# A change to a kernel

A Trainium2 kernel in raw Bass for eight cores. Each change is traced through the code before it is run; then its result is given, and at the end why.

## The inputs

From the reference program:

~~~python
D_MODEL = 1024
BATCH = 4
SEQ = 4096
DEPTH = 1
GRID_W = 64
NA_HEADS = 8
NA_HEAD_DIM = 64
NA_WIDTH = NA_HEADS * NA_HEAD_DIM
NA_WIN_ROWS = 8
NA_WIN_COLS = 16
F_GROUPS = 4
F_GROUP_DIM = 128
F_WIDTH = F_GROUPS * F_GROUP_DIM
MEM_TOKENS = 256
MEM_HEADS = 4
MEM_HEAD_DIM = 128
MEM_WIDTH = MEM_HEADS * MEM_HEAD_DIM
N_BRANCHES = 3
D_FF = 4 * D_MODEL
IN_WIDTH = 3 * NA_WIDTH + F_WIDTH + MEM_WIDTH + N_BRANCHES * D_MODEL
EPS = 1e-6
NEG_INF = -1e30
def setup_inputs(seed: int = 0) -> dict:
    key = jax.random.key(seed)
    ks = jax.random.split(key, 20)
    f32 = jnp.float32
    def w(k, shape, fan_in):
        return jax.random.normal(k, shape, f32) * (fan_in ** -0.5)
    def gain(k, n):
        return 1.0 + 0.02 * jax.random.normal(k, (n,), f32)
    return {
        "x": jax.random.normal(ks[0], (BATCH, SEQ, D_MODEL), f32),
        "mem": jax.random.normal(ks[1], (BATCH, MEM_TOKENS, D_MODEL), f32),
        "norm1_g": gain(ks[2], D_MODEL),
        "w_in": w(ks[3], (D_MODEL, IN_WIDTH), D_MODEL),
        "b_gate": 0.01 * jax.random.normal(ks[4], (N_BRANCHES * D_MODEL,), f32),
        "na_q_g": gain(ks[5], NA_HEAD_DIM),
        "na_k_g": gain(ks[6], NA_HEAD_DIM),
        "na_rpb": 0.1 * jax.random.normal(ks[7], (NA_HEADS, 2 * NA_WIN_ROWS - 1, 2 * NA_WIN_COLS - 1), f32),
        "w_na_o": w(ks[8], (NA_WIDTH, D_MODEL), NA_WIDTH),
        "w_f": w(ks[9], (F_WIDTH, D_MODEL), F_WIDTH),
        "mem_norm_g": gain(ks[10], D_MODEL),
        "w_mem_kv": w(ks[11], (D_MODEL, 2 * MEM_WIDTH), D_MODEL),
        "mem_q_g": gain(ks[12], MEM_HEAD_DIM),
        "mem_k_g": gain(ks[13], MEM_HEAD_DIM),
        "w_mem_o": w(ks[14], (MEM_WIDTH, D_MODEL), MEM_WIDTH),
        "w_out": w(ks[15], (D_MODEL, D_MODEL), D_MODEL),
        "norm2_g": gain(ks[16], D_MODEL),
        "w_ff1": w(ks[17], (D_MODEL, D_FF), D_MODEL),
        "w_ff2": w(ks[18], (D_FF, D_MODEL), D_FF),
    }
~~~

## The kernel

This version passes the check below. Parts that the changes do not touch are left out, as marked.

~~~python
from contextlib import ExitStack
import numpy as np
import ml_dtypes
import concourse.bass as bass
import concourse.mybir as mybir
from concourse.bass_utils import run_bass_kernel_spmd
F32 = mybir.dt.float32
BF16 = mybir.dt.bfloat16
AF = mybir.ActivationFunctionType
ALU = mybir.AluOpType
EPS = 1e-6
NEG = -1e30
D = 1024
SEQ = 4096
NOWN = 2048
NFR = 18
NA_NCH = 13
def na_band(tl):
    if tl < 2:
        return 0, 4, 4 * tl
    return tl - 2, 5, 8
V_G1, V_G2, V_GM, V_BG, V_QG, V_KG, V_MQG, V_MKG = 0, 8, 16, 24, 48, 49, 50, 51
NVEC = 64
NBLK = 17
MEM_BLK = 5
def _mixed(*lists):
    return [it for its in zip(*lists) for it in its]
def _tb(kind, tb):
    return [(kind, tb, hp) for hp in range(4)]
def _vt(t0, n=4):
    return [("v", t, 0) for t in range(t0, t0 + n)]
ITEMS = (_vt(0) + _tb("k", 0) + _tb("q", 0) + _mixed(_vt(4), _tb("k", 1), _tb("q", 1))
         + [("mk", 0, 0), ("mv", 0, 0), ("mk", 0, 2), ("mv", 1, 0)] + _mixed(_vt(8), _tb("k", 2), _tb("q", 2))
         + _mixed(_tb("q", 3)[:3], _tb("k", 3)[:3], _vt(12, 3)) + [("q", 3, 3), ("k", 3, 3), ("k", 4, 0), ("v", 15, 0), ("k", 4, 2)]
         + _vt(16, 2))
NORMED = [i for i, it in enumerate(ITEMS) if it[0] in ("k", "q", "mk")]
UNIT = {i: u for u, i in enumerate(NORMED)}
NU1 = len(NORMED)
LAST_MEM = ITEMS.index(("mv", 1, 0))
LAST_Q = ITEMS.index(("q", 3, 3))
SLOTS = [("f", i) for i in range(30)] + [("q", 0), ("f", 30), ("q", 1), ("f", 31)]
SUMS_AFTER = {0: 1, 5: 2, 9: 3, 13: 4, 17: 5, 21: 6, 24: 7, 26: 8, 28: 9, 31: 10, 34: 11, 37: 12, 40: 13, 43: 14, 46: 15, 49: 16}
SQ_AFTER = {3: 2, 7: 3, 10: 4, **{i: n + 1 for i, n in SUMS_AFTER.items() if 4 <= n < NBLK - 1}}
CAST_AFTER = {1: 1, 6: 2}
WU_AFTER, QZ_AFTER = (34, 41), 53
def h_block(n):
    return n if n < MEM_BLK else n - 1
def is_pair(it):
    return it[0] == "mk" or (it[0] == "k" and it[1] == 4)
BIAS_AT = len(ITEMS) - 4
def blocks_needed(it):
    kind, a, b = it
    if kind in ("mk", "mv"):
        return MEM_BLK + 1
    last = a // 2 if kind == "v" else min(2 * a + 1, 8)
    return (last if last < MEM_BLK else last + 1) + 1
SB = [0]
for _n in range(64):
    SB.append(SB[-1] + (na_band(_n % 16)[1] + 1) // 2)
SCORE_BANKS, OUT_BANKS = (0, 1, 2, 7), (3, 4)
H0, H1 = slice(0, 64), slice(64, 128)
HT_OFF = 0
R1_OFF = 32768
KT_OFF, VA_OFF, QT_OFF = R1_OFF, R1_OFF + 9216, R1_OFF + 18576
KM_OFF, VM_OFF = R1_OFF + 26768, R1_OFF + 27792
W0 = R1_OFF + 28816
ARENA = W0 + 43008
def build():
    nc = bass.Bass("TRN2", target_bir_lowering=False)
    def dram(n, s, d, kind="ExternalInput"):
        return nc.dram_tensor(n, s, d, kind=kind).ap()
    xt_d = dram("xT", [16, 128, 2048], F32)
    memt_d = dram("memT", [128, 2048], F32)
    wqkv_d = dram("w_qkv", [3, 128, 8, 512], F32)
    wu_d = dram("w_u", [128, 8, 512], F32)
    wmq_d = dram("w_mq", [128, 8, 512], F32)
    wg_d = dram("w_gate", [8, 128, 4096], F32)
# ... lines 78 to 82 left out
    vecs_d = dram("vecs", [128, NVEC], F32)
    nab_d = dram("nabias", [4, 128, 2 * NA_NCH, 128], F32)
    tab_d = dram("ftab", [128, 32, 128], BF16)
    cst_d = dram("consts", [128, 4, 128], BF16)
    cwf_d = dram("wftab", [128, 11, 128], BF16)
    xsc_d = dram("xscratch", [64, 2, 32, 512], BF16, kind="Internal")
    y = dram("y", [4, 128, 8, 512], F32, kind="ExternalOutput")
    def wview(w):
        return w.rearrange("(k p) c -> p k c", p=128)
    st = ExitStack()
    with st:
        def sb(n, s, d):
            return st.enter_context(nc.sbuf_tensor(n, s, d))
        def sem(n):
            return st.enter_context(nc.semaphore(n))
        ar = sb("arena", [128, ARENA], BF16)
        def reg(off, n):
            return ar[:, off:off + n]
        def regf(off, n):
            return ar[:, off:off + 2 * n].bitcast(F32)
        cst = sb("cst", [128, 4, 128], BF16)
        vec = sb("vec", [128, NVEC], F32)
# ... lines 105 to 107 left out
        ps = [st.enter_context(nc.psum_tensor("ps%d" % i, [128, 512], F32)) for i in range(8)]
        psb = [p[:].bitcast(BF16) for p in ps]
        ident, blk64, ones, row_dft = cst[:, 0, :], cst[:, 1, :], cst[:, 2, :], cst[:, 3, :]
        HT = reg(HT_OFF, 32768).rearrange("p (k t) -> p k t", k=8)
        KT = reg(KT_OFF, 9216).rearrange("p (h t) -> p h t", h=4)
        Va = reg(VA_OFF, NFR * 520).rearrange("p (f h e) -> p f h e", f=NFR, h=8)
        QT = reg(QT_OFF, 8192).rearrange("p (h t) -> p h t", h=4)
        kmT = reg(KM_OFF, 1024).rearrange("p (h t) -> p h t", h=4)
        vm = reg(VM_OFF, 1024).rearrange("p (c d) -> p c d", c=2)
        xb = [regf(W0 + 4096 * i, 2048) for i in range(3)]
        sq = [reg(W0 + 12288 + 2048 * i, 2048) for i in range(2)]
# ... lines 119 to 123 left out
        wqkv = [reg(W0 + 30720 + 4096 * i, 4096).rearrange("p (k c) -> p k c", k=8) for i in range(3)]
# ... lines 125 to 135 left out
        XT = upper.rearrange("p k (j e) -> p k j e", j=4)
# ... lines 137 to 144 left out
        Z = reg(W0 + 16384, 8192).rearrange("p (m t) -> p m t", m=4)
# ... lines 146 to 150 left out
        cwf = reg(R1_OFF + 16384, 11 * 128).rearrange("p (n c) -> p n c", n=11)
# ... lines 152 to 160 left out
        w2s = [reg(o + 4096, 4096).rearrange("p (k c) -> p k c", k=4) for o in ffw]
        aTs = [upper[:, 4 * i:4 * i + 4, :] for i in range(2)]
        WORDER = ((2, 0), (1, 1), (0, 0))
        wst = [regf(o, 4096).rearrange("p (k c) -> p k c", k=8) for o in (W0 + 22528, QT_OFF)]
        def h_rows(k, r0, n):
            return HT[:, k, r0 * 64:(r0 + n) * 64]
        d_cst = sem("d_cst")
        d_x = [sem("d_x%d" % i) for i in range(3)]
        d_xa = sem("d_xa")
        d_wa, d_wb = [sem("d_wa%d" % i) for i in range(3)], [sem("d_wb%d" % i) for i in range(3)]
        v_cw, a_cw = sem("v_cw"), sem("a_cw")
        d_wkv, d_wu = sem("d_wkv"), sem("d_wu")
        a_warm = sem("a_warm")
        v_vec2, v_one = sem("v_vec2"), sem("v_one")
        a_sq, p_ss, a_ln, a_rs, v_h = sem("a_sq"), sem("p_ss"), sem("a_ln"), sem("a_rs"), sem("v_h")
        p_it, v_it = sem("p_it"), sem("v_it")
# ... lines 177 to 179 left out
        p_s, a_e, v_pm, p_o = sem("p_s"), sem("a_e"), sem("v_pm"), sem("p_o")
# ... lines 181 to 188 left out
        d_wf, d_cwf, p_wf, v_wf = sem("d_wf"), sem("d_cwf"), sem("p_wf"), sem("v_wf")
# ... lines 190 to 196 left out
        FOLD = {0: [(0, 0), (1, 1)], 1: [(2, 2), (3, 3)], 2: [(0, 4), (1, 5), (2, 6), (3, 7)], 3: [(1, 8), (2, 9), (3, 10)]}
        FOLD_FIRST, FOLD_AT = {16: (1,), 18: (5,), 19: (7,)}, {15: (0,), 16: (2,), 17: (3, 4), 18: (6,)}
        FOLD_BANK = (5, 5, 5, 6, 5, 6, 5, 6)
        ZUSE = [(0, 0, "a"), (1, 0, "v"), (2, 64, "v"), (2, 0, "v"), (3, 64, "a")]
        RING = (0, 1, 5, 6, 2, 3, 7, 4)
        def z_bank(q):
            return ps[RING[q % 8]]
        def query_bank(i):
            return ps[i - 2 if i in (2, 3) else 5]
        def score_bank(m, c):
            return ps[(2, 7)[c] if m == 0 else c]
        BR = (0, 2, 1)
        def gate_banks(idx):
            return ps[RING[(2 * idx + 4) % 8]], ps[RING[(2 * idx + 5) % 8]]
        def z_taken(e, q):
            b, i = q // 5, q % 5
            if ZUSE[i][2] == "a":
                e.wait_ge(az, 2 * b + (1 if i == 0 else 2))
            else:
                e.wait_ge(vz, 3 * b + i)
        def sync_prog(e):
            def load_wa(n):
                wi, stage = WORDER[n]
                e.dma_start(out=wst[stage][:, 0:4, :], in_=wqkv_d[wi][:, 0:4, :]).then_inc(d_wa[wi], 16)
            def load_wb(n):
                wi, stage = WORDER[n]
                e.dma_start(out=wst[stage][:, 4:8, :], in_=wqkv_d[wi][:, 4:8, :]).then_inc(d_wb[wi], 16)
            def load_block(n):
                src = memt_d if n == MEM_BLK else xt_d[h_block(n)]
                e.dma_start(out=xb[n % 3], in_=src).then_inc(d_x[n % 3], 16)
            wv, wk, wq = (w for w, _ in WORDER)
            e.dma_start(out=xb[0][:, 0:1024], in_=xt_d[0][:, 0:1024]).then_inc(d_xa, 16)
            e.dma_start(out=xb[0][:, 1024:2048], in_=xt_d[0][:, 1024:2048]).then_inc(d_x[0], 16)
            e.wait_ge(d_xa, 16)
            load_wa(0)
            e.wait_ge(d_x[0], 16)
            load_wb(0)
            e.wait_ge(d_wa[wv], 16)
            load_block(1)
            e.wait_ge(d_wb[wv], 16)
            load_wa(1)
            e.wait_ge(d_x[1], 16)
            load_wb(1)
            e.wait_ge(d_wa[wk], 16)
            load_block(2)
            e.wait_ge(d_wb[wk], 16)
            e.wait_ge(v_cw, 1)
            e.wait_ge(a_cw, 1)
            load_wa(2)
            e.wait_ge(d_x[2], 16)
            load_wb(2)
            e.wait_ge(d_wa[wq], 16)
            for n in range(3, NBLK):
                e.wait_ge(v_h, 8 * (n - 2))
                load_block(n)
            e.wait_ge(p_it, len(ITEMS))
            e.dma_start(out=ftab, in_=tab_d).then_inc(d_tab, 16)
            for i in range(32):
                e.wait_ge(a_x, i + 1)
                for c2 in range(2):
                    e.dma_start(out=xsc_d[i + 32 * c2].rearrange("a j e -> (a j) e"), in_=Xr[i % 4][c2 * 64:(c2 + 1) * 64, :]).then_inc(d_xo[i % 4], 16)
            for s in range(4):
                e.wait_ge(d_xo[s], 32 * 8)
            e.wait_ge(p_u, 32)
            for a in range(2):
                e.dma_start(out=upper[a * 64:(a + 1) * 64], in_=xsc_d[:, a].rearrange("c (k j) e -> c k (j e)", k=8)).then_inc(d_xt, 16)
            e.wait_ge(p_o, 64)
            e.dma_start(out=cwf, in_=cwf_d).then_inc(d_cwf, 16)
            def load_x(tb):
                for h in range(2):
                    e.dma_start(out=x1[tb][:, :, h * 256:(h + 1) * 256], in_=xt_d[2 * tb + h].rearrange("p (k t) -> p k t", k=8)).then_inc(d_xr[tb], 16)
            e.wait_ge(v_mo, 16)
            load_x(0)
# ... lines 270 to 281 left out
        def gpsimd_prog(e):
            def square(i):
                if i == 0:
                    e.wait_ge(v_pm, 48)
                e.wait_ge(m_cp, i + 1)
                if i >= 2:
                    e.wait_ge(m_s, i - 1)
                e.tensor_tensor(out=msq[i % 2], in0=mtq[i % 3], in1=mtq[i % 3], op=ALU.mult).then_inc(m_sq, 1)
            e.wait_ge(v_cw, 3)
            e.wait_ge(a_cw, 3)
            e.dma_start(out=wkv, in_=wview(w_mem_kv)).then_inc(d_wkv, 16)
            e.wait_ge(p_it, LAST_MEM + 1)
            e.dma_start(out=wuf, in_=wu_d[:, 0:4, :]).then_inc(d_wu, 16)
            e.wait_ge(v_wu, 4)
            e.dma_start(out=wuf, in_=wu_d[:, 4:8, :]).then_inc(d_wu, 16)
            e.wait_ge(v_wu, 8)
            e.dma_start(out=nab[0], in_=nab_d[0]).then_inc(d_nab[0], 16)
            e.wait_ge(p_it, LAST_Q + 1)
            e.memset(qzf[0].bitcast(F32), 0.0).then_inc(g_qz, 1)
            e.wait_ge(p_it, len(ITEMS))
            e.memset(qzf[1].bitcast(F32), 0.0).then_inc(g_qz, 1)
            for hp in range(1, 4):
                if hp == 1:
                    e.wait_ge(v_it, len(ITEMS))
                    e.wait_ge(v_h, 8 * NBLK)
                else:
                    e.wait_ge(v_pm, 16 * (hp - 1))
# ... lines 309 to 311 left out
            for i in range(3):
                square(i)
            e.wait_ge(p_o, 64)
            e.dma_start(out=wf, in_=w_f.rearrange("(g p) c -> p g c", p=128)).then_inc(d_wf, 16)
            for dc in range(2):
# ... lines 317 to 336 left out
        def wait_bank_read(e, g):
            grp, i = g // 48, g % 48
            if i < 16:
                e.wait_ge(a_rl, 16 * grp + i + 1)
            else:
                e.wait_ge(v_f2, 32 * grp + i - 16 + 1)
        def ff_bank(g):
            return ps[RING[(g + 6) % 8]]
        def out_bank(w):
            return ps[RING[(4 + w % 6) % 8]]
        def sums_bank(tb):
            return ps[RING[2 + tb % 2]]
        def merged_mul(idx):
            return (idx // 3) * 5 + (1, 2, 4)[idx % 3]
        def tensor_prog(e):
            def token_sums(n):
                out = ps[7][:, (n % 2) * 256:(n % 2) * 256 + 256]
                if n == 0:
                    e.wait_ge(a_sq, 1)
                else:
                    e.wait_ge(a_sq, n + 2)
                if n >= 1:
                    e.wait_ge(a_ln, n)
                for k in range(8):
                    if n == 0 and k == 4:
                        e.wait_ge(a_sq, 2)
                    ins = e.matmul(out, lhsT=ones, rhs=sq[n % 2][:, k * 256:(k + 1) * 256], start=(k == 0), stop=(k == 7))
                ins.then_inc(p_ss, 1)
            def head_sums(i):
                u = UNIT[i]
                if u >= 2:
                    e.wait_ge(f_ln, u - 1)
                e.wait_ge(f_sq, u + 1)
                mat = ones if ITEMS[i][0] == "mk" else blk64
                e.matmul(ps[5 + u % 2][:], lhsT=mat, rhs=hsq[u % 2], start=True, stop=True).then_inc(f_s, 1)
            def project(i):
                kind, a, b = it = ITEMS[i]
                out = ps[i % 5][:]
                if i >= 5:
                    e.wait_ge(v_it, i - 4)
                if i > 0:
                    e.wait_ge(v_h, 8 * blocks_needed(it))
                if kind in ("mk", "mv"):
                    e.wait_ge(d_wkv, 16)
                else:
                    n = "vkq".index(kind) + 1
                    e.wait_ge(v_cw, n)
                    if i > 0:
                        e.wait_ge(a_cw, n)
                if is_pair(it):
                    for n in (b, b + 1):
                        half = out[:, (n - b) * 256:(n - b) * 256 + 256]
                        for k in range(8):
                            if kind == "mk":
                                ins = e.matmul(half, lhsT=wkv[:, k, n * 128:(n + 1) * 128], rhs=hm[:, k, :], start=(k == 0), stop=(k == 7))
                            else:
                                ins = e.matmul(half, lhsT=wqkv[1][:, k, n * 128:(n + 1) * 128], rhs=h_rows(k, 32, 4), start=(k == 0), stop=(k == 7))
                    ins.then_inc(p_it, 1)
                    return
                for k in range(8):
                    if i == 0:
                        e.wait_ge(v_h, k + 1)
                        if k == 4:
                            e.wait_ge(a_cw, 1)
                    if kind == "v":
                        ins = e.matmul(out, lhsT=h_rows(k, 2 * a, 2), rhs=wqkv[2][:, k, :], start=(k == 0), stop=(k == 7))
                    elif kind == "mv":
                        ins = e.matmul(out, lhsT=hm[:, k, a * 128:(a + 1) * 128], rhs=wkv[:, k, 512:1024], start=(k == 0), stop=(k == 7))
                    else:
                        w = wqkv["qkv".index(kind)][:, k, b * 128:(b + 1) * 128]
                        ins = e.matmul(out, lhsT=w, rhs=h_rows(k, 8 * a, 8), start=(k == 0), stop=(k == 7))
                ins.then_inc(p_it, 1)
            e.wait_ge(d_cst, 32)
            token_sums(0)
            for i in range(len(ITEMS)):
                project(i)
                if i - 1 in UNIT:
                    head_sums(i - 1)
                if i in SUMS_AFTER:
                    token_sums(SUMS_AFTER[i])
            def slot_in(t, half):
                kind, i = SLOTS[t]
                out = ps[5 + t % 2][:]
# ... lines 420 to 432 left out
                if half == 1:
                    ins.then_inc(p_u if kind == "f" else p_mq, 1)
            def slot_out(t):
                kind, i = SLOTS[t]
                out = ps[5 + t % 2][:]
                if kind == "f":
                    e.wait_ge(v_u, i + 1)
                    e.matmul(out, lhsT=row_dft, rhs=Ur[i % 2], start=True, stop=True).then_inc(p_x, 1)
                else:
                    e.wait_ge(m_sq, i + 1)
                    e.matmul(out, lhsT=ones, rhs=msq[i % 2], start=True, stop=True).then_inc(m_s, 1)
# ... lines 444 to 457 left out
            def outputs(n):
                hp, tl, par = n // 16, n % 16, n % 2
                b0, nb, voff = na_band(tl)
                e.wait_ge(v_pm, n + 1)
                if n >= 2:
                    e.wait_ge(a_ot, n - 1)
                for hh in range(2):
                    for j in range(nb):
                        ins = e.matmul(ps[OUT_BANKS[par]][:, hh * 65:(hh + 1) * 65], lhsT=PTm[n % 3][:, j * 256 + hh * 128:j * 256 + (hh + 1) * 128],
                                       rhs=Va[:, b0 + j, 2 * hp + hh, :], start=(j == 0), stop=(j == nb - 1))
                ins.then_inc(p_o, 1)
            def turn_outputs(n):
                par = n % 2
                e.wait_ge(v_on, n + 1)
                e.transpose(out=psb[OUT_BANKS[par]][:, 512:640], in_=onb[par][:], identity=ident).then_inc(p_ot, 1)
            def query_projection(i):
                h, tb = i // 4, i % 4
                if i in (2, 3):
                    e.wait_ge(a_e, 179 + i)
                elif i == 4:
                    e.wait_ge(m_ln, 2)
                else:
                    e.wait_ge(m_cp, i)
                for k in range(8):
                    ins = e.matmul(query_bank(i)[:], lhsT=wmq[:, k, h * 128:(h + 1) * 128], rhs=h_rows(k, 8 * tb, 8), start=(k == 0), stop=(k == 7))
                ins.then_inc(p_mq, 1)
# ... lines 484 to 616 left out
            def norm_sums(w):
                tb, d = w // 8, w % 8
                if d == 0 and tb >= 2:
                    e.wait_ge(n_ln, tb - 1)
                elif w == 0:
                    e.wait_ge(a_g, 96)
                elif w == 8:
                    e.wait_ge(v_m, 160)
                e.wait_ge(n_sq, w + 1)
                e.matmul(sums_bank(tb)[:], lhsT=ones, rhs=nsq[w % 4], start=(d == 0), stop=(d == 7)).then_inc(n_s, 1)
# ... lines 627 to 672 left out
                    ins.then_inc(p_f2, 1)
        def scalar_prog(e):
            def token_squares(n):
                if n == 0:
                    e.wait_ge(d_xa, 16)
                    e.activation(out=sq[0][:, 0:1024], in_=xb[0][:, 0:1024], func=AF.Square).then_inc(a_sq, 1)
                    e.wait_ge(d_x[0], 16)
                    e.activation(out=sq[0][:, 1024:2048], in_=xb[0][:, 1024:2048], func=AF.Square).then_inc(a_sq, 1)
                    return
                e.wait_ge(d_x[n % 3], 16 * (n // 3 + 1))
                if n >= 2:
                    e.wait_ge(p_ss, n - 1)
                e.activation(out=sq[n % 2], in_=xb[n % 3], func=AF.Square).then_inc(a_sq, 1)
            def token_rstd(n):
                e.wait_ge(p_ss, n + 1)
                if n >= 2:
                    e.wait_ge(v_h, 8 * (n - 1))
                r = rs[n % 2]
                e.activation(out=r, in_=ps[7][:, (n % 2) * 256:(n % 2) * 256 + 256], func=AF.Ln, scale=1.0 / D, bias=EPS).then_inc(a_ln, 1)
                e.wait_ge(a_ln, n + 1)
                e.activation(out=r, in_=r, func=AF.Exp, scale=-0.5).then_inc(a_rs, 1)
            def head_squares(i):
                u = UNIT[i]
                e.wait_ge(p_it, i + 1)
                if u >= 2:
                    e.wait_ge(f_s, u - 1)
                e.activation(out=hsq[u % 2], in_=ps[i % 5][:], func=AF.Square).then_inc(f_sq, 1)
            def head_rstd(i):
                u, t = UNIT[i], tf[UNIT[i] % 2]
                inv = 1.0 / 128 if ITEMS[i][0] == "mk" else 1.0 / 64
                e.wait_ge(f_s, u + 1)
                if u >= 2:
                    e.wait_ge(v_it, NORMED[u - 2] + 1)
                e.activation(out=t, in_=ps[5 + u % 2][:], func=AF.Ln, scale=inv, bias=EPS).then_inc(f_ln, 1)
                e.wait_ge(f_ln, u + 1)
                e.activation(out=t, in_=t, func=AF.Exp, scale=-0.5).then_inc(f_ex, 1)
            def cast_w(n):
                wi, stage = WORDER[n]
                e.wait_ge(d_wb[wi], 16)
                e.activation(out=wqkv[wi][:, 4:8, :], in_=wst[stage][:, 4:8, :], func=AF.Copy).then_inc(a_cw, 1)
            def bias_exp(hp, piece):
                if piece == 0:
                    e.wait_ge(d_nab[hp % 2], 16 * (hp // 2 + 1))
                c = slice(*((0, 7), (7, 14), (14, 20), (20, 26))[piece])
                e.activation(out=nab[hp % 2][:, c, :], in_=nab[hp % 2][:, c, :], func=AF.Exp).then_inc(a_nab, 1)
            e.dma_start(out=cst[:], in_=cst_d).then_inc(d_cst, 16)
            e.dma_start(out=vec[:], in_=vecs_d).then_inc(d_cst, 16)
            e.wait_ge(v_one, 1)
            e.activation(out=vec2[:, 3:4], in_=vec2[:, 2:3], func=AF.Square).then_inc(a_warm, 1)
            token_squares(0)
            token_rstd(0)
            cast_w(0)
            token_squares(1)
            for i in range(len(ITEMS)):
# ... lines 727 to 729 left out
                    head_rstd(i - 1)
                if i in SUMS_AFTER:
                    token_rstd(SUMS_AFTER[i])
                if i in CAST_AFTER:
                    cast_w(CAST_AFTER[i])
                if i in SQ_AFTER:
                    token_squares(SQ_AFTER[i])
                if i >= BIAS_AT:
                    bias_exp(0, i - BIAS_AT)
            def query_ln(u):
                t1 = mtf[u % 2]
                if u >= 2:
                    e.wait_ge(v_mq, u - 1)
                e.wait_ge(m_s, u + 1)
                e.activation(out=t1, in_=ps[5 if u < 2 else 6][:], func=AF.Ln, scale=1.0 / 128, bias=EPS).then_inc(m_ln, 1)
            def query_rstd(u):
                t1 = mtf[u % 2]
                e.wait_ge(m_ln, u + 1)
                e.activation(out=t1, in_=t1, func=AF.Exp, scale=-0.5).then_inc(m_ex, 1)
            for s in range(68):
                if s == 62:
                    query_ln(0)
                if s >= 4:
                    n = s - 4
                    hp, tl, par = n // 16, n % 16, n % 2
                    e.wait_ge(p_ot, n + 1)
                    e.activation(out=oT[:, hp, tl * 128:(tl + 1) * 128], in_=psb[OUT_BANKS[par]][:, 512:640], func=AF.Copy).then_inc(a_ot, 1)
                if s < 64:
                    n, tl, par = s, s % 16, s % 2
# ... lines 759 to 761 left out
                    for bi in range((nb + 1) // 2):
                        use = SB[n] + bi
                        ncol = min(512, (nb - 2 * bi) * 256)
                        e.wait_ge(p_s, use + 1)
                        e.activation(out=PTr[par][:, bi * 512:bi * 512 + ncol], in_=ps[SCORE_BANKS[use % 4]][:, 0:ncol], func=AF.Exp).then_inc(a_e, 1)
                if s == 62:
                    query_rstd(0)
# ... lines 769 to 771 left out
                if s % 2 == 1 and s // 2 < 34 and SLOTS[s // 2][0] == "f":
                    i = SLOTS[s // 2][1]
                    e.wait_ge(p_x, i + 1)
                    if i >= 4:
                        e.wait_ge(d_xo[i % 4], 32 * (i // 4))
                    e.activation(out=Xr[i % 4], in_=ps[5 + s // 2 % 2][:], func=AF.Copy).then_inc(a_x, 1)
                if s // 16 < 3 and s % 16 >= 12:
                    bias_exp(s // 16 + 1, s % 16 - 12)
            for i in range(3, 21):
                if i < 19:
# ... lines 782 to 786 left out
                    for c in range(2):
                        e.wait_ge(p_ms, 2 * m + c + 1)
                        e.activation(out=pt[(2 * m + c) % 4], in_=score_bank(m, c)[:], func=AF.Exp).then_inc(a_me, 1)
                if i >= 5:
                    m = i - 5
# ... lines 792 to 817 left out
            def norm_rstd(tb):
                r = nrs[tb % 2]
                if tb >= 2:
                    e.wait_ge(v_ht, 8 * (tb - 1))
                e.wait_ge(n_s, 8 * tb + 8)
                e.activation(out=r, in_=sums_bank(tb)[:], func=AF.Ln, scale=1.0 / D, bias=EPS).then_inc(n_ln, 1)
                e.wait_ge(n_ln, tb + 1)
                e.activation(out=r, in_=r, func=AF.Exp, scale=-0.5).then_inc(n_rs, 1)
# ... lines 826 to 861 left out
        def vector_prog(e):
            def token_scale(n):
                e.wait_ge(a_rs, n + 1)
                gcol = V_GM if n == MEM_BLK else V_G1
                b = h_block(n)
                for k in range(8):
                    dst = hm[:, k, :] if n == MEM_BLK else HT[:, k, 256 * b:256 * b + 256]
                    e.scalar_tensor_tensor(out=dst, in0=xb[n % 3][:, k * 256:(k + 1) * 256], scalar=vec[:, gcol + k:gcol + k + 1],
                                           in1=rs[n % 2], op0=ALU.mult, op1=ALU.mult).then_inc(v_h, 1)
            def take(i):
                kind, a, b = it = ITEMS[i]
                src = ps[i % 5][:]
                if kind == "v":
                    e.wait_ge(p_it, i + 1)
                    e.tensor_copy(out=Va[:, a, :, 0:64], in_=src.rearrange("p (h d) -> p h d", h=8)).then_inc(v_it, 1)
                    return
                if kind == "mv":
                    e.wait_ge(p_it, i + 1)
                    e.tensor_copy(out=vm[:, a, :], in_=src).then_inc(v_it, 1)
                    return
# ... lines 882 to 894 left out
                if it == ("q", 0, 0):
                    e.wait_ge(v_cw, 2)
                    e.wait_ge(a_cw, 2)
                e.scalar_tensor_tensor(out=dst, in0=src, scalar=gain, in1=t, op0=ALU.mult, op1=ALU.mult).then_inc(v_it, 1)
            e.memset(vec2[:, 2:3], 1.0).then_inc(v_one, 1)
            e.memset(Va[:, :, :, 64:65], 1.0).then_inc(v_one, 1)
            e.wait_ge(d_cst, 32)
            e.tensor_scalar(out=vec2[:, 0:1], in0=vec[:, V_QG:V_QG + 1], scalar1=0.125, scalar2=None, op0=ALU.mult).then_inc(v_vec2, 1)
            e.tensor_scalar(out=vec2[:, 1:2], in0=vec[:, V_MQG:V_MQG + 1], scalar1=float(128 ** -0.5), scalar2=None, op0=ALU.mult).then_inc(v_vec2, 1)
            e.wait_ge(v_vec2, 2)
            e.wait_ge(v_one, 2)
            def fold_wu(half):
                e.wait_ge(d_wu, 16 * (half + 1))
                w = wu[:, 4 * half:4 * half + 4, :]
                A, B = wuf[:, :, 0:256], wuf[:, :, 256:512]
                A4, B4 = A.rearrange("p k (g i) -> p k g i", g=4), B.rearrange("p k (g i) -> p k g i", g=4)
                e.tensor_tensor(out=w[:, :, 0:256], in0=A, in1=B, op=ALU.add).then_inc(v_wu, 1)
                e.tensor_tensor(out=w[:, :, 260:512].rearrange("p k (g i) -> p k g i", g=4), in0=A4[:, :, :, 1:64], in1=B4[:, :, :, 1:64], op=ALU.subtract).then_inc(v_wu, 1)
                e.wait_ge(v_wu, 4 * half + 1)
                e.tensor_copy(out=w[:, :, 0:256:64], in_=A[:, :, 0:256:64]).then_inc(v_wu, 1)
                e.tensor_copy(out=w[:, :, 256:260], in_=B[:, :, 0:256:64]).then_inc(v_wu, 1)
            def copy_queries(hp):
                for hh, pr in enumerate((H0, H1)):
                    e.tensor_copy(out=qzz[hp % 2][pr, :, hh, :], in_=QT[pr, hp, :].rearrange("p (t q) -> p t q", t=16)).then_inc(v_qz, 1)
            def cast_w(n):
                wi, stage = WORDER[n]
                e.wait_ge(d_wa[wi], 16)
                e.tensor_copy(out=wqkv[wi][:, 0:4, :], in_=wst[stage][:, 0:4, :]).then_inc(v_cw, 1)
            cast_w(0)
            token_scale(0)
            for i in range(len(ITEMS)):
# ... lines 926 to 939 left out
            def copy_mem_queries(i, bank):
                e.wait_ge(p_mq, i + 1)
                if i >= 3:
                    e.wait_ge(m_sq, i - 2)
                    e.wait_ge(v_mq, i - 2)
                e.tensor_copy(out=mtq[i % 3], in_=bank[:]).then_inc(m_cp, 1)
            def scale_mem_queries(u):
                e.wait_ge(m_ex, u + 1)
                if u >= 2:
                    e.wait_ge(p_ms, 2 * (u - 1))
                e.wait_ge(m_cp, u + 1)
                e.scalar_tensor_tensor(out=mqb[u % 2], in0=mtq[u % 3], scalar=vec2[:, 1:2], in1=mtf[u % 2], op0=ALU.mult, op1=ALU.mult).then_inc(v_mq, 1)
            for s in range(67):
# ... lines 953 to 960 left out
                if s >= 3:
                    n = s - 3
                    par = n % 2
                    pov = ps[OUT_BANKS[par]][:, 0:130].rearrange("p (h e) -> p h e", h=2)
                    e.wait_ge(p_o, n + 1)
                    e.reciprocal(out=rc[:, 2 * par:2 * par + 2], in_=pov[:, :, 64]).then_inc(v_r, 1)
                    if n >= 2:
# ... lines 968 to 992 left out
            def store_wf(q):
                m, half = q // 2, q % 2
                e.wait_ge(p_wf, q + 1)
                e.tensor_copy(out=Wf2[:, m, half * 512:(half + 1) * 512], in_=ps[FOLD_BANK[q]][:]).then_inc(v_wf, 1)
# ... lines 997 to 1036 left out
            def normed(tb, d):
                e.wait_ge(n_rs, tb + 1)
                e.scalar_tensor_tensor(out=h2T[:, d, tb * 512:(tb + 1) * 512], in0=x1[tb][:, d, :], scalar=vec[:, V_G2 + d:V_G2 + d + 1],
                                       in1=nrs[tb % 2], op0=ALU.mult, op1=ALU.mult).then_inc(v_ht, 1)
# ... lines 1041 to 1061 left out
            def _(e):
                tensor_prog(e)
            @block.scalar
            def _(e):
                scalar_prog(e)
            @block.vector
            def _(e):
                vector_prog(e)
            @block.gpsimd
            def _(e):
                gpsimd_prog(e)
            @block.sync
            def _(e):
                sync_prog(e)
    return nc
def _grid_rows(hf):
    r = np.arange(64)
    return r if hf == 0 else 63 - r
# ... lines 1080 to 1099 left out
def _bf16(a):
    return np.ascontiguousarray(a.astype(np.float32)).astype(ml_dtypes.bfloat16)
def _row_dft(hf):
    out = np.zeros((64, 2, 2, 2, 32))
    r, j = _grid_rows(hf)[:, None], np.arange(32)[None, :]
    ang = 2.0 * np.pi * ((r * j) % 64) / 64.0
    im = -np.sin(ang)
    im[:, 0] = np.where(r[:, 0] % 2 == 0, 1.0, -1.0)
    for c in range(2):
        out[:, c, c, 0] = np.cos(ang)
        out[:, c, c, 1] = im
    return out.reshape(128, 128)
# ... lines 1112 to 1127 left out
def _fold_tables():
    m = np.arange(128)
    nrm = 1.0 / np.sqrt(4096.0 * 128.0)
    full = np.zeros((4, 128, 512))
    for g in range(4):
        for i in range(64):
            full[g, :, g * 64 + i] = np.cos(2.0 * np.pi * ((m * i) % 128) / 128.0) * nrm
        full[g, :, 256 + g] = np.where(m % 2 == 0, 1.0, -1.0) * nrm
        for i in range(1, 64):
            full[g, :, 260 + g * 63 + i - 1] = np.sin(2.0 * np.pi * ((m * i) % 128) / 128.0) * nrm
    pick = [(0, 0), (1, 0), (2, 1), (3, 1), (0, 2), (1, 2), (2, 2), (3, 2), (1, 3), (2, 3), (3, 3)]
    return _bf16(np.stack([full[g][:, c * 128:(c + 1) * 128] for g, c in pick], axis=1))
def _consts(hf):
    c = np.zeros((128, 4, 128))
    c[:, 0] = np.eye(128)
    c[:64, 1, :64] = 1.0
    c[64:, 1, 64:] = 1.0
    c[:, 2] = 1.0
    c[:, 3] = _row_dft(hf)
    return _bf16(c)
def _vecs(norm1_g, norm2_g, mem_norm_g, b_gate, na_q_g, na_k_g, mem_q_g, mem_k_g):
    v = np.zeros((128, NVEC), np.float32)
    v[:, V_G1:V_G1 + 8] = np.asarray(norm1_g, np.float32).reshape(8, 128).T
    v[:, V_G2:V_G2 + 8] = np.asarray(norm2_g, np.float32).reshape(8, 128).T
    v[:, V_GM:V_GM + 8] = np.asarray(mem_norm_g, np.float32).reshape(8, 128).T
    v[:, V_BG:V_BG + 24] = np.asarray(b_gate, np.float32).reshape(24, 128).T
    v[:, V_QG] = np.tile(np.asarray(na_q_g, np.float32), 2)
    v[:, V_KG] = np.tile(np.asarray(na_k_g, np.float32), 2)
    v[:, V_MQG] = np.asarray(mem_q_g, np.float32)
    v[:, V_MKG] = np.asarray(mem_k_g, np.float32)
    return v
def _chunks(w):
    return np.ascontiguousarray(w.reshape(-1, 128, w.shape[1]).transpose(1, 0, 2))
def make_in_maps(x, mem, norm1_g, w_in, b_gate, na_q_g, na_k_g, na_rpb, w_na_o, w_f,
                 mem_norm_g, w_mem_kv, mem_q_g, mem_k_g, w_mem_o, w_out, norm2_g, w_ff1, w_ff2):
    f = lambda a: np.ascontiguousarray(np.asarray(a, np.float32))
    x, mem, w_in, w_ff1, w_ff2 = f(x), f(mem), f(w_in), f(w_ff1), f(w_ff2)
    i = np.arange(64)
    cols = np.concatenate([g * 128 + i for g in range(4)] + [g * 128 + np.where(i == 0, 64, 128 - i) for g in range(4)])
# ... lines 1167 to 1170 left out
        gates = [_chunks(w_in[:, 2560 + br * 1024:2560 + (br + 1) * 1024])[:, :, sl].reshape(128, 1024) for br in range(3)]
        w_gate[dc] = np.concatenate(gates + [na_o[:, :, sl].reshape(128, 512), mem_o[:, :, sl].reshape(128, 512)], axis=1)
    shared = {
        "w_qkv": np.stack([_chunks(w_in[:, 512 * n:512 * (n + 1)]) for n in range(3)]),
        "w_u": _chunks(w_in[:, 1536:2048][:, cols]),
        "w_mq": _chunks(w_in[:, 2048:2560]),
        "w_gate": w_gate,
# ... lines 1178 to 1193 left out
_NC_CACHE = {}
def kernel(**inputs):
    maps = make_in_maps(**inputs)
    if "nc" not in _NC_CACHE:
        _NC_CACHE["nc"] = build()
    nc = _NC_CACHE["nc"]
    res = run_bass_kernel_spmd(nc, maps, core_ids=list(range(8)))
    out = np.zeros((4, SEQ, D), np.float32)
    for c in range(8):
        b, hf = c // 2, c % 2
        own = np.asarray(res.results[c]["y"]).transpose(0, 3, 2, 1).reshape(32, 64, D)
        out[b].reshape(64, 64, D)[_grid_rows(hf)[:32]] = own
    return out
~~~

## The check

Each version is built for the chip and then run in the instruction-level simulator with its race detector on. The run must end, and the outputs must be finite and agree with the reference within bounds. A version can fail by a data race, a semaphore race, a deadlock, NaN or inf, wrong values, a read of memory that it has not written, or a refusal by the build. The simulator fills memory that was never written with NaN and refuses most reads of bytes that still belong to an earlier tile.

## Change 1, to the kernel above

~~~diff
--- before.py
+++ after.py
@@ -29,19 +29,20 @@
     return [(kind, tb, hp) for hp in range(4)]
 def _vt(t0, n=4):
     return [("v", t, 0) for t in range(t0, t0 + n)]
-ITEMS = (_vt(0) + _tb("k", 0) + _tb("q", 0) + _mixed(_vt(4), _tb("k", 1), _tb("q", 1))
-         + [("mk", 0, 0), ("mv", 0, 0), ("mk", 0, 2), ("mv", 1, 0)] + _mixed(_vt(8), _tb("k", 2), _tb("q", 2))
-         + _mixed(_tb("q", 3)[:3], _tb("k", 3)[:3], _vt(12, 3)) + [("q", 3, 3), ("k", 3, 3), ("k", 4, 0), ("v", 15, 0), ("k", 4, 2)]
-         + _vt(16, 2))
+_K1, _Q1, _K2, _Q2, _K3, _Q3 = _tb("k", 1), _tb("q", 1), _tb("k", 2), _tb("q", 2), _tb("k", 3), _tb("q", 3)
+ITEMS = (_vt(0) + _tb("k", 0)[:3] + _vt(4, 1) + _tb("k", 0)[3:] + _vt(5, 1) + _tb("q", 0)[:2] + _vt(6, 1) + _tb("q", 0)[2:] + _vt(7, 1)
+         + _mixed(_K1, _Q1, _vt(8)) + [("mk", 0, 0), ("mv", 0, 0), ("mk", 0, 2), ("mv", 1, 0)]
+         + _mixed(_K2[:2], _Q2[:2], _vt(12, 2)) + _mixed(_K2[2:], _Q2[2:]) + _mixed(_Q3[:2], _K3[:2], _vt(14, 2))
+         + _mixed(_Q3[2:], _K3[2:], [("k", 4, 0), ("k", 4, 2)]) + _vt(16, 2))
 NORMED = [i for i, it in enumerate(ITEMS) if it[0] in ("k", "q", "mk")]
 UNIT = {i: u for u, i in enumerate(NORMED)}
 NU1 = len(NORMED)
 LAST_MEM = ITEMS.index(("mv", 1, 0))
 LAST_Q = ITEMS.index(("q", 3, 3))
 SLOTS = [("f", i) for i in range(30)] + [("q", 0), ("f", 30), ("q", 1), ("f", 31)]
-SUMS_AFTER = {0: 1, 5: 2, 9: 3, 13: 4, 17: 5, 21: 6, 24: 7, 26: 8, 28: 9, 31: 10, 34: 11, 37: 12, 40: 13, 43: 14, 46: 15, 49: 16}
+SUMS_AFTER = {0: 1, 4: 2, 8: 3, 12: 4, 15: 5, 19: 6, 22: 7, 25: 8, 28: 9, 31: 10, 34: 11, 37: 12, 40: 13, 43: 14, 46: 15, 49: 16}
 SQ_AFTER = {3: 2, 7: 3, 10: 4, **{i: n + 1 for i, n in SUMS_AFTER.items() if 4 <= n < NBLK - 1}}
-CAST_AFTER = {1: 1, 6: 2}
+CAST_AFTER = {1: 1, 7: 2}
 WU_AFTER, QZ_AFTER = (34, 41), 53
 def h_block(n):
     return n if n < MEM_BLK else n - 1
@@ -71,7 +72,7 @@
         return nc.dram_tensor(n, s, d, kind=kind).ap()
     xt_d = dram("xT", [16, 128, 2048], F32)
     memt_d = dram("memT", [128, 2048], F32)
-    wqkv_d = dram("w_qkv", [3, 128, 8, 512], F32)
+    wqkv_d = dram("w_qkv", [3, 2, 128, 8, 256], F32)
     wu_d = dram("w_u", [128, 8, 512], F32)
     wmq_d = dram("w_mq", [128, 8, 512], F32)
     wg_d = dram("w_gate", [8, 128, 4096], F32)
@@ -161,7 +162,7 @@
         w2s = [reg(o + 4096, 4096).rearrange("p (k c) -> p k c", k=4) for o in ffw]
         aTs = [upper[:, 4 * i:4 * i + 4, :] for i in range(2)]
         WORDER = ((2, 0), (1, 1), (0, 0))
-        wst = [regf(o, 4096).rearrange("p (k c) -> p k c", k=8) for o in (W0 + 22528, QT_OFF)]
+        wst = [regf(o, 4096).rearrange("p (h k c) -> h p k c", h=2, k=8) for o in (W0 + 22528, QT_OFF)]
         def h_rows(k, r0, n):
             return HT[:, k, r0 * 64:(r0 + n) * 64]
         d_cst = sem("d_cst")
@@ -215,37 +216,26 @@
             else:
                 e.wait_ge(vz, 3 * b + i)
         def sync_prog(e):
-            def load_wa(n):
+            def load_w(n):
                 wi, stage = WORDER[n]
-                e.dma_start(out=wst[stage][:, 0:4, :], in_=wqkv_d[wi][:, 0:4, :]).then_inc(d_wa[wi], 16)
-            def load_wb(n):
-                wi, stage = WORDER[n]
-                e.dma_start(out=wst[stage][:, 4:8, :], in_=wqkv_d[wi][:, 4:8, :]).then_inc(d_wb[wi], 16)
+                e.dma_start(out=wst[stage][0], in_=wqkv_d[wi, 0]).then_inc(d_wa[wi], 16)
+                e.dma_start(out=wst[stage][1], in_=wqkv_d[wi, 1]).then_inc(d_wb[wi], 16)
+            def load_halves(n):
+                e.dma_start(out=xb[n][:, 0:1024], in_=xt_d[n][:, 0:1024]).then_inc(d_xa, 16)
+                e.dma_start(out=xb[n][:, 1024:2048], in_=xt_d[n][:, 1024:2048]).then_inc(d_x[n], 16)
             def load_block(n):
                 src = memt_d if n == MEM_BLK else xt_d[h_block(n)]
                 e.dma_start(out=xb[n % 3], in_=src).then_inc(d_x[n % 3], 16)
-            wv, wk, wq = (w for w, _ in WORDER)
-            e.dma_start(out=xb[0][:, 0:1024], in_=xt_d[0][:, 0:1024]).then_inc(d_xa, 16)
-            e.dma_start(out=xb[0][:, 1024:2048], in_=xt_d[0][:, 1024:2048]).then_inc(d_x[0], 16)
-            e.wait_ge(d_xa, 16)
-            load_wa(0)
-            e.wait_ge(d_x[0], 16)
-            load_wb(0)
-            e.wait_ge(d_wa[wv], 16)
-            load_block(1)
-            e.wait_ge(d_wb[wv], 16)
-            load_wa(1)
-            e.wait_ge(d_x[1], 16)
-            load_wb(1)
-            e.wait_ge(d_wa[wk], 16)
+            e.dma_start(out=cst[:], in_=cst_d).then_inc(d_cst, 16)
+            e.dma_start(out=vec[:], in_=vecs_d).then_inc(d_cst, 16)
+            load_halves(0)
+            load_w(0)
+            load_halves(1)
+            load_w(1)
             load_block(2)
-            e.wait_ge(d_wb[wk], 16)
             e.wait_ge(v_cw, 1)
             e.wait_ge(a_cw, 1)
-            load_wa(2)
-            e.wait_ge(d_x[2], 16)
-            load_wb(2)
-            e.wait_ge(d_wa[wq], 16)
+            load_w(2)
             for n in range(3, NBLK):
                 e.wait_ge(v_h, 8 * (n - 2))
                 load_block(n)
@@ -255,13 +245,13 @@
                 e.wait_ge(a_x, i + 1)
                 for c2 in range(2):
                     e.dma_start(out=xsc_d[i + 32 * c2].rearrange("a j e -> (a j) e"), in_=Xr[i % 4][c2 * 64:(c2 + 1) * 64, :]).then_inc(d_xo[i % 4], 16)
+            e.wait_ge(p_o, 64)
+            e.dma_start(out=cwf, in_=cwf_d).then_inc(d_cwf, 16)
             for s in range(4):
                 e.wait_ge(d_xo[s], 32 * 8)
             e.wait_ge(p_u, 32)
             for a in range(2):
                 e.dma_start(out=upper[a * 64:(a + 1) * 64], in_=xsc_d[:, a].rearrange("c (k j) e -> c k (j e)", k=8)).then_inc(d_xt, 16)
-            e.wait_ge(p_o, 64)
-            e.dma_start(out=cwf, in_=cwf_d).then_inc(d_cwf, 16)
             def load_x(tb):
                 for h in range(2):
                     e.dma_start(out=x1[tb][:, :, h * 256:(h + 1) * 256], in_=xt_d[2 * tb + h].rearrange("p (k t) -> p k t", k=8)).then_inc(d_xr[tb], 16)
@@ -287,8 +277,7 @@
                 if i >= 2:
                     e.wait_ge(m_s, i - 1)
                 e.tensor_tensor(out=msq[i % 2], in0=mtq[i % 3], in1=mtq[i % 3], op=ALU.mult).then_inc(m_sq, 1)
-            e.wait_ge(v_cw, 3)
-            e.wait_ge(a_cw, 3)
+            e.wait_ge(v_cw, 4)
             e.dma_start(out=wkv, in_=wview(w_mem_kv)).then_inc(d_wkv, 16)
             e.wait_ge(p_it, LAST_MEM + 1)
             e.dma_start(out=wuf, in_=wu_d[:, 0:4, :]).then_inc(d_wu, 16)
@@ -351,15 +340,15 @@
         def tensor_prog(e):
             def token_sums(n):
                 out = ps[7][:, (n % 2) * 256:(n % 2) * 256 + 256]
-                if n == 0:
-                    e.wait_ge(a_sq, 1)
+                if n < 2:
+                    e.wait_ge(a_sq, 2 * n + 1)
                 else:
-                    e.wait_ge(a_sq, n + 2)
+                    e.wait_ge(a_sq, n + 3)
                 if n >= 1:
                     e.wait_ge(a_ln, n)
                 for k in range(8):
-                    if n == 0 and k == 4:
-                        e.wait_ge(a_sq, 2)
+                    if n < 2 and k == 4:
+                        e.wait_ge(a_sq, 2 * n + 2)
                     ins = e.matmul(out, lhsT=ones, rhs=sq[n % 2][:, k * 256:(k + 1) * 256], start=(k == 0), stop=(k == 7))
                 ins.then_inc(p_ss, 1)
             def head_sums(i):
@@ -369,20 +358,32 @@
                 e.wait_ge(f_sq, u + 1)
                 mat = ones if ITEMS[i][0] == "mk" else blk64
                 e.matmul(ps[5 + u % 2][:], lhsT=mat, rhs=hsq[u % 2], start=True, stop=True).then_inc(f_s, 1)
+            def wait_weights(kind, half):
+                if kind == "q":
+                    e.wait_ge(v_cw, 3 + half)
+                else:
+                    e.wait_ge((v_cw, a_cw)[half], "vk".index(kind) + 1)
+            def project_half(i, half):
+                wait_weights("v", half)
+                cols = slice(256 * half, 256 * half + 256)
+                for k in range(8):
+                    if i == 0 and half == 0:
+                        e.wait_ge(v_h, k + 1)
+                    ins = e.matmul(ps[i][:, cols], lhsT=h_rows(k, 2 * i, 2), rhs=wqkv[2][:, k, cols], start=(k == 0), stop=(k == 7))
+                if half == 1:
+                    ins.then_inc(p_it, 1)
             def project(i):
                 kind, a, b = it = ITEMS[i]
                 out = ps[i % 5][:]
                 if i >= 5:
                     e.wait_ge(v_it, i - 4)
-                if i > 0:
-                    e.wait_ge(v_h, 8 * blocks_needed(it))
+                e.wait_ge(v_h, 8 * blocks_needed(it))
                 if kind in ("mk", "mv"):
                     e.wait_ge(d_wkv, 16)
                 else:
-                    n = "vkq".index(kind) + 1
-                    e.wait_ge(v_cw, n)
-                    if i > 0:
-                        e.wait_ge(a_cw, n)
+                    wait_weights(kind, 0 if kind == "v" or b < 2 else 1)
+                    if kind == "v":
+                        wait_weights(kind, 1)
                 if is_pair(it):
                     for n in (b, b + 1):
                         half = out[:, (n - b) * 256:(n - b) * 256 + 256]
@@ -394,10 +395,6 @@
                     ins.then_inc(p_it, 1)
                     return
                 for k in range(8):
-                    if i == 0:
-                        e.wait_ge(v_h, k + 1)
-                        if k == 4:
-                            e.wait_ge(a_cw, 1)
                     if kind == "v":
                         ins = e.matmul(out, lhsT=h_rows(k, 2 * a, 2), rhs=wqkv[2][:, k, :], start=(k == 0), stop=(k == 7))
                     elif kind == "mv":
@@ -408,8 +405,13 @@
                 ins.then_inc(p_it, 1)
             e.wait_ge(d_cst, 32)
             token_sums(0)
+            project_half(0, 0)
+            project_half(1, 0)
             for i in range(len(ITEMS)):
-                project(i)
+                if i < 2:
+                    project_half(i, 1)
+                else:
+                    project(i)
                 if i - 1 in UNIT:
                     head_sums(i - 1)
                 if i in SUMS_AFTER:
@@ -673,11 +675,11 @@
                     ins.then_inc(p_f2, 1)
         def scalar_prog(e):
             def token_squares(n):
-                if n == 0:
-                    e.wait_ge(d_xa, 16)
-                    e.activation(out=sq[0][:, 0:1024], in_=xb[0][:, 0:1024], func=AF.Square).then_inc(a_sq, 1)
-                    e.wait_ge(d_x[0], 16)
-                    e.activation(out=sq[0][:, 1024:2048], in_=xb[0][:, 1024:2048], func=AF.Square).then_inc(a_sq, 1)
+                if n < 2:
+                    e.wait_ge(d_xa, 16 * (n + 1))
+                    e.activation(out=sq[n][:, 0:1024], in_=xb[n][:, 0:1024], func=AF.Square).then_inc(a_sq, 1)
+                    e.wait_ge(d_x[n], 16)
+                    e.activation(out=sq[n][:, 1024:2048], in_=xb[n][:, 1024:2048], func=AF.Square).then_inc(a_sq, 1)
                     return
                 e.wait_ge(d_x[n % 3], 16 * (n // 3 + 1))
                 if n >= 2:
@@ -709,14 +711,12 @@
             def cast_w(n):
                 wi, stage = WORDER[n]
                 e.wait_ge(d_wb[wi], 16)
-                e.activation(out=wqkv[wi][:, 4:8, :], in_=wst[stage][:, 4:8, :], func=AF.Copy).then_inc(a_cw, 1)
+                e.activation(out=wqkv[wi][:, :, 256:512], in_=wst[stage][1], func=AF.Copy).then_inc(a_cw, 1)
             def bias_exp(hp, piece):
                 if piece == 0:
                     e.wait_ge(d_nab[hp % 2], 16 * (hp // 2 + 1))
                 c = slice(*((0, 7), (7, 14), (14, 20), (20, 26))[piece])
                 e.activation(out=nab[hp % 2][:, c, :], in_=nab[hp % 2][:, c, :], func=AF.Exp).then_inc(a_nab, 1)
-            e.dma_start(out=cst[:], in_=cst_d).then_inc(d_cst, 16)
-            e.dma_start(out=vec[:], in_=vecs_d).then_inc(d_cst, 16)
             e.wait_ge(v_one, 1)
             e.activation(out=vec2[:, 3:4], in_=vec2[:, 2:3], func=AF.Square).then_inc(a_warm, 1)
             token_squares(0)
@@ -730,8 +730,8 @@
                     head_rstd(i - 1)
                 if i in SUMS_AFTER:
                     token_rstd(SUMS_AFTER[i])
-                if i in CAST_AFTER:
-                    cast_w(CAST_AFTER[i])
+                if i in CAST_AFTER and CAST_AFTER[i] == 1:
+                    cast_w(1)
                 if i in SQ_AFTER:
                     token_squares(SQ_AFTER[i])
                 if i >= BIAS_AT:
@@ -919,7 +919,10 @@
             def cast_w(n):
                 wi, stage = WORDER[n]
                 e.wait_ge(d_wa[wi], 16)
-                e.tensor_copy(out=wqkv[wi][:, 0:4, :], in_=wst[stage][:, 0:4, :]).then_inc(v_cw, 1)
+                e.tensor_copy(out=wqkv[wi][:, :, 0:256], in_=wst[stage][0]).then_inc(v_cw, 1)
+                if n == 2:
+                    e.wait_ge(d_wb[wi], 16)
+                    e.tensor_copy(out=wqkv[wi][:, :, 256:512], in_=wst[stage][1]).then_inc(v_cw, 1)
             cast_w(0)
             token_scale(0)
             for i in range(len(ITEMS)):
@@ -1171,7 +1174,7 @@
         gates = [_chunks(w_in[:, 2560 + br * 1024:2560 + (br + 1) * 1024])[:, :, sl].reshape(128, 1024) for br in range(3)]
         w_gate[dc] = np.concatenate(gates + [na_o[:, :, sl].reshape(128, 512), mem_o[:, :, sl].reshape(128, 512)], axis=1)
     shared = {
-        "w_qkv": np.stack([_chunks(w_in[:, 512 * n:512 * (n + 1)]) for n in range(3)]),
+        "w_qkv": np.stack([np.stack([_chunks(w_in[:, 256 * n:256 * (n + 1)]) for n in (2 * m, 2 * m + 1)]) for m in range(3)]),
         "w_u": _chunks(w_in[:, 1536:2048][:, cols]),
         "w_mq": _chunks(w_in[:, 2048:2560]),
         "w_gate": w_gate,
~~~

### Trace

1. Hunks in order.
   - ITEMS is reordered; SUMS_AFTER and CAST_AFTER are retimed.
   - `w_qkv` becomes [3,2,128,8,256] and `wst` becomes two column halves.
   - sync: `load_w`, `load_halves` and the cst/vec loads are issued back to back, touching `d_cst, d_xa, d_x, d_wa, d_wb`. The `cwf` load moves earlier.
   - gpsimd waits only on `v_cw` 4.
   - tensor: `token_sums` thresholds change; `wait_weights` and `project_half` are added (ps[0], ps[1]).
   - scalar: block 1 is squared in halves, its cast covers columns 256:512, and it no longer does cast 2.
   - vector: cast 2 does both halves.
   - host: the weights are repacked.

2. Shapes. `regf(o, 4096)` splits "(h k c)" with h=2, k=8, so c=256. `wst[stage][0]` is [128,8,256], matching `wqkv_d[wi, 0]`. The host stacks `_chunks(w_in[:, 256*n:256*(n+1)])` for n=2m, 2m+1, so half 1 holds columns 256..511 of matrix m. The casts write `[:, :, 0:256]` and `[:, :, 256:512]`. These agree.

3. Item indices. v0-3 are 0-3, k0 is 4,5,6,8, v4 is 7, v5 is 9, q0 is 10,11,13,14, v6 is 12, v7 is 15. K1/Q1/v8-11 fill 16-27, memory items 28-31, K2/Q2 with v12,13 fill 32-41, Q3/K3/v14,15 fill 42-47. Then 48-53 end with q(3,3) at 51 and k(4,2) at 53, and v16,17 are 54,55. The total is 56, with no item lost.

4. Can an item need a block not yet summed? Item 7 (v4) needs 3 blocks; sums 2 follows item 4. Item 12 needs 4; sums 3 follows 8. Item 18 (v8) needs 5; sums 4 follows 12. Item 24 (v10) needs 7; sums 6 follows 19. Item 34 (v12) needs 8; sums 7 follows 22. Item 42 needs 9; sums 8 follows 25. Item 50 needs 10; sums 9 follows 28. The scale placement in vector's loop is left out, but the producers come well ahead.

5. Squares. `a_sq` is 2 after block 0, 4 after block 1, 5 after block 2. `token_sums(1)` waits 3 then 4, and `token_sums(2)` waits 5 = n+3. Squares 2, 3, 4 come at scalar steps 3, 7, 10, before sums at 4, 8, 12; squares 5 at 12 precedes sums 5 at 15. Counts are consistent.

6. Weights on tensor. Kind k with b<2 waits `v_cw` 2, else `a_cw` 2. The pair (k,4,0) uses columns 0-255 and (k,4,2) uses 256-511, as waited. Kind q waits `v_cw` 3 or 4, and vector's cast 2 increments twice. v waits both halves. `project_half(0,0)` and `(1,0)` wait `v_cw` 1, and the former waits `v_h` up to 8, which covers rows 0-3 for both.

7. PSUM in `project_half`. Half 1's `start` clears the bits of the whole bank, including half 0's columns. Half 0's eight matmuls are already issued, and the Trainium skill states that only bits are cleared and data stays, so nothing further accumulates there. `p_it` follows half 1 and matmuls complete in order.

8. Staging reuse. `load_w(2)` overwrites stage 0 after `v_cw` 1 and `a_cw` 1, both readers of the v weights. Stage 1 is QT; `take` at ("q",0,0) waits `v_cw` 2 and `a_cw` 2. For gpsimd's `wkv`, `v_cw` 4 follows `d_wa[0]`, which follows sync's `a_cw` 1 wait, so stage 0 is free. `wkv`'s own address is left out.

9. `cwf` before the scratch waits. `wait_ge(p_o, 64)` waits for attention's last output; the final `d_xo` and `p_u` concern slots whose last transfer comes at s=67. The `cwf` range R1+16384..17792 lies in Va, whose last read is output 63. Nothing printed makes output 63 depend on `upper`, so no cycle appears.

10. Removed sync waits. Gone are `d_xa` 16, `d_x[0]`, `d_wa[wv]`, `d_wb[wv]`, `d_x[1]`, `d_wa[wk]`, `d_wb[wk]`, `d_x[2]`, `d_wa[wq]`. Which semaphores now have two DMAs in flight? `d_cst` has two, but tensor and vector wait only for 32, the total. `d_wa[wi]` and `d_wb[wi]` have one each. `d_x[0]` and `d_x[1]` get one each; blocks 3 and 4 come only after `v_h` 8 and 16, which follow the earlier loads through squares and rstd. `d_x[2]` gets block 2, then block 5 after `v_h` 24.

11. `d_xa` remains. `load_halves(0)` does `.then_inc(d_xa, 16)` for xb[0][:, 0:1024]; after the other half and the two `load_w(0)` DMAs, `load_halves(1)` does `.then_inc(d_xa, 16)` for xb[1][:, 0:1024]. No wait separates them on sync. Scalar waits `e.wait_ge(d_xa, 16 * (n + 1))`: 16 for block 0, 32 for block 1.

12. Does the same queue order them? The Trainium skill's DMA page says a DMA's 16 is the sum of per-engine increments from engines that finish independently, that completion is not FIFO per issuing engine, and that two in-flight DMAs sharing one semaphore can let the lower threshold pass before the first has landed. Here 128 partitions give k=16. Fifteen increments from block 0 plus one early one from block 1 make 16 while a share of xb[0] is still in flight. Scalar would then square stale bytes of `xb[0][:, 0:1024]`.

13. Does something else close it? Before the first `d_xa` wait scalar does only `wait_ge(v_one, 1)` and the warm-up. Sync's next wait is `v_cw` 1, after both `d_xa` DMAs are issued. The wait for 32 is sound; the wait for 16 is not. This one stays open: different increments can meet it.

14. Weighing. Layout, item order, bank use and staging reuse close on printed lines; no deadlock or build limit shows. The one fault is `d_xa` shared by two unordered DMAs with an intermediate threshold, met at scalar's first data wait. A possible data race on xb[0] is its consequence, so the semaphore race ranks first. The forecast is that the race detector will report `d_xa`; the doubt is whether it treats DMAs of one queue as ordered.

Verdict before the run: it fails with a semaphore race (chance of passing: 14 in 100).

### Result

The version was refused by the build.

~~~text
AssertionError: Cannot rearrange SBTensorHandle or PSumTensorHandle across different partitions
  line 1201, in kernel: _NC_CACHE["nc"] = build()
  line 165, in build: wst = [regf(o, 4096).rearrange("p (h k c) -> h p k c", h=2, k=8) for o in (W0 + 22528, QT_OFF)]
~~~

## Trying a fix

The assertion, raised at line 165 while `build()` ran, rejects the new `wst` view "p (h k c) -> h p k c": it puts h ahead of the partition axis p, and a view of an `SBTensorHandle` or `PSumTensorHandle` may not be rearranged across partitions. Step 2 checked sizes only. The repair must supply two [128, 8, 256] views per stage with p first. `regf(o, 4096)` spans 8192 BF16 columns, so half h is `regf(o + 4096 * h, 2048)`. A list of halves keeps all five uses, `wst[stage][0]` and `[1]`, as they are. The build stopped before simulation, so steps 11 to 13 were untested: both first-half loads add 16 to `d_xa` with no wait between, and engines finish independently, so the wait for 16 can count block 1's increments. One semaphore per block closes that without serialising the loads.

~~~diff
--- before.py
+++ after.py
@@ -163,10 +163,10 @@
         aTs = [upper[:, 4 * i:4 * i + 4, :] for i in range(2)]
         WORDER = ((2, 0), (1, 1), (0, 0))
-        wst = [regf(o, 4096).rearrange("p (h k c) -> h p k c", h=2, k=8) for o in (W0 + 22528, QT_OFF)]
+        wst = [[regf(o + 4096 * h, 2048).rearrange("p (k c) -> p k c", k=8) for h in range(2)] for o in (W0 + 22528, QT_OFF)]
         def h_rows(k, r0, n):
             return HT[:, k, r0 * 64:(r0 + n) * 64]
         d_cst = sem("d_cst")
         d_x = [sem("d_x%d" % i) for i in range(3)]
-        d_xa = sem("d_xa")
+        d_xa = [sem("d_xa%d" % i) for i in range(2)]
         d_wa, d_wb = [sem("d_wa%d" % i) for i in range(3)], [sem("d_wb%d" % i) for i in range(3)]
         v_cw, a_cw = sem("v_cw"), sem("a_cw")
@@ -222,5 +222,5 @@
                 e.dma_start(out=wst[stage][1], in_=wqkv_d[wi, 1]).then_inc(d_wb[wi], 16)
             def load_halves(n):
-                e.dma_start(out=xb[n][:, 0:1024], in_=xt_d[n][:, 0:1024]).then_inc(d_xa, 16)
+                e.dma_start(out=xb[n][:, 0:1024], in_=xt_d[n][:, 0:1024]).then_inc(d_xa[n], 16)
                 e.dma_start(out=xb[n][:, 1024:2048], in_=xt_d[n][:, 1024:2048]).then_inc(d_x[n], 16)
             def load_block(n):
@@ -677,5 +677,5 @@
             def token_squares(n):
                 if n < 2:
-                    e.wait_ge(d_xa, 16 * (n + 1))
+                    e.wait_ge(d_xa[n], 16)
                     e.activation(out=sq[n][:, 0:1024], in_=xb[n][:, 0:1024], func=AF.Square).then_inc(a_sq, 1)
                     e.wait_ge(d_x[n], 16)
~~~

Each half view keeps the partition axis first and covers 2048 floats, the two together exactly the old stage, so the assertion goes and the casts see the repacked columns. Each `d_xa` semaphore gets one DMA and one threshold of 16. The cost is one more semaphore, which should fit. The remaining risk is in the left-out vector loop, whose order with the new items is unseen, and in the left-out address of `wkv`; the printed counts agree, so a pass is likely. Chance of passing: 85 in 100.

The patched version passed the check.

The run confirms that the build accepts the two views per stage and that the whole patched version passes; it was not run on a chip. The patch cures the refusal and gives up no overlap and no part of the change, at the price of one more semaphore. The `d_xa` hunks were never run apart, so no run shows that the shared semaphore would have been reported. The printed code shows no other place to mend.

## Why change 1 failed

The deciding rule comes from the message. It fits the Trainium skill's statement that an operand's partitions come from dim 0 of its access pattern alone. Before the change `wst` was protected by its pattern `"p (k c) -> p k c"`, with `p` left first, and the weight halves were cut along `k` by slicing.

On a chip. The build refuses this version, so no program exists and nothing reaches a chip.

The trace in hindsight. Step 2 went wrong: "`regf(o, 4096)` splits "(h k c)" with h=2, k=8, so c=256. `wst[stage][0]` is [128,8,256]". It checked the sizes and assumed that the view could be formed. The printed code gave the warning: the shown on-chip views, such as `HT`, `KT`, `Va` and the old `wst`, keep `p` first.

Step 14's "no deadlock or build limit shows" rests on that gap. Its "The one fault is `d_xa`" is false for the same reason, and the build stopped before the race detector could report anything.

Steps 10 to 13 found a second fault, `d_xa` shared by two DMAs in flight with a wait at 16. That reasoning agrees with the Trainium skill's advice of one semaphore per in-flight slot, and the patched version follows it. What the detector would have said of the shared form was not run.

To carry over. When a change adds a `rearrange` on a view of an `SBTensorHandle` or `PSumTensorHandle`, as in this raw Bass kernel, check that the partition axis stays in front before checking sizes; there a free-dimension split moved ahead of `p` is refused, even if the next index would remove it.
